# A change to a kernel

A Trainium2 kernel in raw Bass. Each change is traced through the code before it is run; then its result is given, and at the end why.

## The inputs

From the reference program:

~~~python
D_MODEL = 1024
BATCH = 1
SEQ = 256
DEPTH = 1
RET_HEADS = 8
RET_HEAD_DIM = 128
RET_WIDTH = RET_HEADS * RET_HEAD_DIM
RET_CHUNK = 128
ROPE_BASE = 10000.0
GN_EPS = 1e-5
POOL_WINDOWS = (2, 4, 8, 16)
POOL_GROUPS = len(POOL_WINDOWS)
POOL_WIDTH = D_MODEL
POOL_GROUP = POOL_WIDTH // POOL_GROUPS
N_BRANCHES = 2
IN_WIDTH = 4 * RET_WIDTH + POOL_WIDTH + N_BRANCHES * D_MODEL
N_EXPERTS = 32
TOP_K = 4
D_FF = D_MODEL
SWIGLU_ALPHA = 1.702
SWIGLU_LIMIT = 7.0
EXPERT_BLOCK = 128
PLE_DIM = 256
RMS_EPS = 1e-6
kernel_name = "hybrid_retention_pool_moe_block"
_drawn_inputs = setup_inputs
def setup_inputs(seed: int = 0) -> dict:
    key = jax.random.key(seed)
    ks = jax.random.split(key, 24)
    f32 = jnp.float32
    nrm = lambda k, shape, scale: jax.random.normal(k, shape, f32) * scale
    L = DEPTH
    return {
        "x": nrm(ks[0], (BATCH, SEQ, D_MODEL), 1.0),
        "p": nrm(ks[1], (DEPTH, BATCH, SEQ, PLE_DIM), 1.0),
        "positions": jnp.broadcast_to(jnp.arange(SEQ, dtype=jnp.int32)[None], (BATCH, SEQ)),
        "g_mix_norm": 1.0 + nrm(ks[2], (L, D_MODEL), 0.05),
        "w_in": nrm(ks[3], (L, D_MODEL, IN_WIDTH), D_MODEL ** -0.5),
        "g_ret_norm": 1.0 + nrm(ks[4], (L, RET_WIDTH), 0.05),
        "w_pool": nrm(ks[5], (L, POOL_GROUPS, POOL_GROUP, POOL_GROUP), POOL_GROUP ** -0.5),
        "pool_scale": 1.0 + nrm(ks[6], (L, POOL_WIDTH), 0.05),
        "w_branch": nrm(ks[7], (L, N_BRANCHES, RET_WIDTH, D_MODEL), RET_WIDTH ** -0.5),
        "w_out": nrm(ks[8], (L, D_MODEL, D_MODEL), D_MODEL ** -0.5),
        "g_ffn_norm": 1.0 + nrm(ks[9], (L, D_MODEL), 0.05),
        "w_router": nrm(ks[10], (L, D_MODEL, N_EXPERTS), D_MODEL ** -0.5),
        "b_router": nrm(ks[11], (L, N_EXPERTS), 0.01),
        "w_gate_up": nrm(ks[12], (L, N_EXPERTS, D_MODEL, 2 * D_FF), D_MODEL ** -0.5),
        "b_gate_up": nrm(ks[13], (L, N_EXPERTS, 2 * D_FF), 0.01),
        "w_down": nrm(ks[14], (L, N_EXPERTS, D_FF, D_MODEL), D_FF ** -0.5),
        "b_down": nrm(ks[15], (L, N_EXPERTS, D_MODEL), 0.01),
        "g_ple_norm": 1.0 + nrm(ks[16], (L, D_MODEL), 0.05),
        "w_ple_gate": nrm(ks[17], (L, D_MODEL, D_MODEL), D_MODEL ** -0.5),
        "w_ple_proj": nrm(ks[18], (L, PLE_DIM, D_MODEL), PLE_DIM ** -0.5),
        "g_final": 1.0 + nrm(ks[19], (D_MODEL,), 0.05),
    }
def setup_inputs(seed=0):
    import zlib
    import numpy as np
    out = dict(_drawn_inputs(seed))
    spreads = {}
    factors = {'b_gate_up': 8.0, 'b_down': 8.0, 'g_ple_norm': 7.371}
    for name, (base, spread) in spreads.items():
        noise = np.random.default_rng([zlib.crc32(name.encode()), seed]).standard_normal(out[name].shape)
        drawn = base * np.exp(spread * noise) if base else spread * noise
        out[name] = __import__('jax').numpy.asarray(drawn.astype(out[name].dtype))
    for name, factor in factors.items():
        out[name] = (out[name] * factor).astype(out[name].dtype)
    return out
~~~

## The kernel

This version passes the check below. Parts that the changes do not touch are left out, as marked.

~~~python
from contextlib import ExitStack
import concourse.bass as bass
from concourse import mybir
F32 = mybir.dt.float32
F32R = mybir.dt.float32r
I32 = mybir.dt.int32
ALU = mybir.AluOpType
ACT = mybir.ActivationFunctionType
AX = mybir.AxisListType
P = 128
SEQ, D = 256, 1024
TILES = SEQ // P
KD = D // P
HEADS = 8
N_EXPERTS, TOP_K = 32, 4
WINDOWS = (2, 4, 8, 16)
BLOCK = 64
# ... lines 18 to 25 left out
N = 512
COLUMN_BLOCKS = [0, 1, 2, 3, 4, 5, 8, 9, 6, 7, 10, 11, 12, 13]
POOL_AFTER = 12
MIXER_SLOTS = 6
POOL_CHUNK = 2 * POOL_AFTER
BRANCH, OUT = len(COLUMN_BLOCKS), len(COLUMN_BLOCKS) + 4
MIXER_BLOCKS = OUT + 2
MIXER_CHUNKS = 2 * MIXER_BLOCKS + 1
PARTS = 4
# ... lines 35 to 41 stand in the diff
RING = (0, 1, 2, 4, 5, 3)
BIGS = len(RING)
FINE_RING = (0, 1, 2, 3, 4, 5, 8, 9, 10, 11, 6, 7)
EXTRAS = 6
ALL_USED = FINE + (PAIRS - 1) * PER_PAIR
PLE_BLOCK = MIXER_BLOCKS
def chunk_of(piece):
    c = piece // 2
# ... lines 50 to 55 left out
ONES = TRI + P
IOTA = ONES + P
# ... lines 58 to 65 stand in the diff
    def __init__(self, sem, tag):
# ... lines 67 to 73 stand in the diff
        self.act_ready = sem(tag + "_act_ready")
        self.act_xposed = sem(tag + "_act_xposed")
        self.actT_ready = sem(tag + "_actT_ready")
        self.os_ready = sem(tag + "_os_ready")
        self.sw_ready = sem(tag + "_sw_ready")
        self.swt_done = sem(tag + "_swt_done")
        self.st_ready = sem(tag + "_st_ready")
# ... lines 81 to 84 left out
        self.order = sem(tag + "_order")
# ... lines 86 to 90 left out
        self.start, self.per_turn, self.before = self.n, per_turn, self.n
# ... lines 92 to 97 left out
def build(nc, t):
    ctx = ExitStack()
    with ctx:
        def sem(name):
            return ctx.enter_context(nc.semaphore(name))
        def sb(name, shape, over=None, before=0):
            views = []
            if over:
                with ExitStack() as freed:
                    if before:
                        freed.enter_context(nc.sbuf_tensor(name + "_before", [P, before], F32))
                    for n, part in over:
                        views.append(freed.enter_context(nc.sbuf_tensor(n, part, F32R)))
            return [ctx.enter_context(nc.sbuf_tensor(name, shape, F32))] + views
        ring, w_split = sb("ring", [P, SLOTS, SLOT], (("w_split", [P, PIECES, 2, PIECE]),), MIXER_SLOTS * SLOT)
        x, = sb("x", [P, TILES, D])
        transposed = [P, KD, SEQ]
        xn, over_xn = sb("xn", [P, TILES, D], (("over_xn", transposed),))
        hT, over_hT = sb("hT", transposed, (("over_hT", transposed),))
        B = [sb(f"B{i}", [P, 2048], ((f"over_B{i}", transposed),)) for i in range(9)]
        over_B2, over_B3, over_B4, over_B5 = (B[i][1] for i in (2, 3, 4, 5))
        B = [buffers[0] for buffers in B]
# ... lines 120 to 125 stand in the diff
        mergedT_parts = (over_B5, over_xn)
        ps = ctx.enter_context(nc.psum_tensor("ps", [P, 8, N], F32))
        ident = const[:, IDENT:IDENT + P]
        tri = const[:, TRI:TRI + P]
        ones = const[:, ONES:ONES + P]
        def rows(buf, width=D):
# ... lines 132 to 149 left out
        hg_rows = B[6][0:KD // 2, 3 * P:5 * P]
# ... lines 151 to 154 left out
        nsin = B[8][:, 4 * P:5 * P].rearrange("p (t f) -> p t f", t=TILES)
# ... lines 156 to 163 stand in the diff
        onehot, weighted = (B[3][:, i:i + SEQ].rearrange("p (t s) -> p t s", t=TILES) for i in (256, 512))
        p_in = B[3][:, 768:1280].rearrange("p (t n) -> p t n", t=TILES)
        pT = B[3][:, 1280:1792].rearrange("p (c s) -> p c s", c=2)
        EP = N_EXPERTS + 2
        at = [0]
        def piece(n):
            at[0] += n
            return B[4][:, at[0] - n:at[0]]
# ... lines 172 to 174 left out
        logit = piece(TILES * 36).rearrange("p (t e) -> p t e", t=TILES)
        marked = piece(TILES * 36).rearrange("p (t e) -> p t e", t=TILES)
        top = piece(TILES * 8).rearrange("p (t e) -> p t e", t=TILES)
        mask = piece(TILES * N_EXPERTS).rearrange("p (t e) -> p t e", t=TILES)
        mask_flat = mask.rearrange("p t e -> p (t e)")
        expo = piece(TILES * N_EXPERTS).rearrange("p (t e) -> p t e", t=TILES)
        counts = piece(N_EXPERTS)[0:1, :].bitcast(I32)
# ... lines 182 to 189 stand in the diff
        ple = rows(B[7])
        b_down = B[8][0:N_EXPERTS, 0:D]
        g_final = B[8][:, D:2 * D]
        result = rows(B[0])
        ple_gate = B[1][:, :].rearrange("p (h t n) -> p h t n", h=2, t=TILES)
        pos, ss, rstd, neg, tot = (small[:, 2 * i:2 * i + 2] for i in range(5))
        ss_half = small[:, 10:10 + 2 * TILES].rearrange("p (n t) -> p n t", n=2)
# ... lines 197 to 202 stand in the diff
        extra_loaded = [sem(f"extra_loaded{i}") for i in range(EXTRAS)]
# ... lines 204 to 206 left out
        hT_hi, ypT_hi, yrT_hi, mT_hi = map(sem, ("hT_hi", "ypT_hi", "yrT_hi", "mT_hi"))
        pool_projected = sem("pool_projected")
        pos_cast, vec_psum, vecs_read = map(sem, ("pos_cast", "vec_psum", "vecs_read"))
        angles_ready, sin_ready = sem("angles_ready"), sem("sin_ready")
        ss_ready, xn_ready, xT_psum, hT_ready = map(sem, ("ss_ready", "xn_ready", "xT_psum", "hT_ready"))
        hT_first, logitT_psum, logitT_ready = map(sem, ("hT_first", "logitT_psum", "logitT_ready"))
        gate_first_tile, half_squares, scaled = map(sem, ("gate_first_tile", "half_squares", "scaled"))
# ... lines 214 to 216 left out
        rotated, qkT_psum, qkT_ready, kz_ready = map(sem, ("rotated", "qkT_psum", "qkT_ready", "kz_ready"))
        ret_psum, scores_ready, kv_ready, ret_read = map(sem, ("ret_psum", "scores_ready", "kv_ready", "ret_read"))
        square_in, squared, sig_g = sem("square_in"), sem("squared"), sem("sig_g")
        pool_psum, mixT_ready, ypT_ready = map(sem, ("pool_psum", "mixT_ready", "ypT_ready"))
        yret_ready, yrT_psum, yrT_ready = map(sem, ("yret_ready", "yrT_psum", "yrT_ready"))
        branch_read, mT_psum, mT_ready, x_ready = map(sem, ("branch_read", "mT_psum", "mT_ready", "x_ready"))
        logits_psum, exp_in, exp_ready = map(sem, ("logits_psum", "exp_in", "exp_ready"))
        mask_ready, comb_ready, route_psum, route_ready = map(sem, ("mask_ready", "comb_ready", "route_psum", "route_ready"))
        bias_psum, bias_read, ple_read = map(sem, ("bias_psum", "bias_read", "ple_read"))
        pT_psum, pT_ready, ple_psum = sem("pT_psum"), sem("pT_ready"), sem("ple_psum")
        gate_sig, out_ready = sem("gate_sig"), sem("out_ready")
        first = ExpertSemaphores(sem, "first")
        more = ExpertSemaphores(sem, "more")
# ... lines 230 to 302 left out
        left_body = {n: sem(f"left_body_{n}") for n in ("sp", "pe", "act", "dve")}
        def more_pairs(name, eng, body, skipped, before=None):
# ... lines 305 to 321 left out
        def _(sp):
            def load(c, src, k):
                if c >= MIXER_SLOTS:
                    former = c - MIXER_SLOTS
                    if former == POOL_CHUNK:
                        sp.wait_ge(pool_projected, 4)
                    else:
                        sp.wait_ge(lo_ready, 2 * (former - (former > POOL_CHUNK)) + 2)
                dst = ring[:, c % MIXER_SLOTS, :].rearrange("p (k n) -> p k n", k=k)
                sp.dma_start(dst, src).then_inc(mixer_loaded[c % MIXER_SLOTS], 16)
            for i in range(TILES):
                sp.dma_start(x[:, i, :], t["x"][0, i * P:(i + 1) * P, :]).then_inc(x_loaded[i], 16)
            for i, g in enumerate((t["g_mix_norm"], t["g_ret_norm"], t["pool_scale"], t["g_ffn_norm"], t["g_ple_norm"])):
                sp.dma_start(vec_rows[KD * i:KD * (i + 1), :], g[0].rearrange("(k p) -> k p", p=P)).then_inc(vec_loaded, 16)
            sp.dma_start(hg_rows, t["g_ffn_norm"][0].rearrange("(m q) -> m q", q=2 * P)).then_inc(vec_loaded, 16)
            sp.dma_start(pos_int, t["positions"][0].rearrange("(i p) -> i p", p=P)).then_inc(vec_loaded, 16)
# ... lines 338 to 357 left out
            def load_fine(f):
# ... lines 359 to 366 left out
                sp.dma_start(fine_slot(f), w).then_inc(fine_signal(f), 16)
            def load_big(s, q, e):
# ... lines 369 to 374 left out
                sp.dma_start(big_slot(q), w).then_inc(s.loaded[RING[q % BIGS]], 16)
            def load_early(f):
                former = MIXER_CHUNKS - 1 - (MIXER_CHUNKS - 1 - f) % MIXER_SLOTS
                sp.wait_ge(lo_ready, 2 * (former - 1) + 2)
                load_fine(f)
            def load_after_piece(f):
                piece = PARTS * MIXER_BLOCKS - 1 - (PARTS * MIXER_BLOCKS - 1 - (fine_unit(f) - MIXER_SLOTS)) % PIECES
                sp.wait_ge(piece_used, piece + 1)
                load_fine(f)
            load_early(5)
            sp.wait_ge(piece_used, PARTS * (BRANCH + 3))
# ... lines 386 to 388 left out
            sp.wait_ge(branch_read, 3)
            load_fine(16)
# ... lines 391 to 398 stand in the diff
            load_early(4)
# ... lines 400 to 402 left out
            sp.wait_ge(logitT_psum, 1)
            load_fine(14)
            for q in range(3):
                sp.wait_ge(used, 2 * q + 2)
                load_big(first, q, 2 + q % 2)
            for f in range(SLOTS + EXTRAS, FINE):
                sp.wait_ge(used, f - SLOTS - EXTRAS + 7)
                load_fine(f)
            for q in range(3, BIGS):
                sp.wait_ge(used, SLOTS + EXTRAS + 2 * (q - 3) + 2)
                load_big(first, q, 2 + q % 2)
            for q in range(BIGS, PER_PAIR):
                sp.wait_ge(used, FINE + q - BIGS + 1)
                load_big(first, q, 2 + q % 2)
            with sp.Fori(2, PAIRS) as pair:
                for q in range(PER_PAIR):
                    sp.wait_ge(used, PER_PAIR * pair + q + FINE - PER_PAIR - BIGS + 1)
                    load_big(first, q, 2 * pair + q % 2)
            def body(j, e, low):
                for q in range(PER_PAIR):
                    if q >= BIGS:
                        sp.wait_ge(more.chunk_used, PER_PAIR * j + q - BIGS + 1)
                    load_big(more, q, e)
                sp.wait_ge(more.pair_done, j + 1)
            def skipped():
                for s in range(BIGS):
                    sp.sem_inc(more.loaded[s], 32)
            sp.wait_ge(route_ready, 1)
            more_pairs("sp", sp, body, skipped, before=(used, ALL_USED))
            w_gate = t["w_ple_gate"][0].rearrange("(k p) n -> p k n", p=P)
            for n in range(2):
                for half in range(2):
                    at = 2 * n + half
                    sp.wait_ge(used, ALL_USED - BIGS + at // 2 + 1)
                    sp.dma_start(ring[:, at, :].rearrange("p (k n) -> p k n", k=4),
                                 w_gate[:, 4 * half:4 * half + 4, n * N:(n + 1) * N]).then_inc(mixer_loaded[at], 16)
            for i in range(TILES):
                sp.wait_ge(scaled, i + 1)
                sp.wait_ge(out_ready, i + 1)
                sp.dma_start(t["y"][0, i * P:(i + 1) * P, :], result[:, i, :]).then_inc(stored, 16)
            sp.wait_ge(stored, 16 * TILES)
        @block.tensor
        def _(pe):
            def mm(out, lhsT, rhs, start, stop):
                return pe.matmul(out, lhsT, rhs, start=start, stop=stop, skip_group_check=True)
# ... lines 448 to 470 left out
            def project(block, parts, n_bank, ready=None):
                for part in range(PARTS):
                    if ready:
                        pe.wait_ge(*ready(part))
                    pe.wait_ge(lo_ready, PARTS * block + part + 1)
                    products(PARTS * block + part, part, 0, parts, n_bank)
                    products(PARTS * block + part, part, 1, parts, n_bank).then_inc(piece_used, 1)
            def project_by_tile(block, parts, n_bank, first_done):
                for part in range(PARTS):
                    pe.wait_ge(lo_ready, PARTS * block + part + 1)
                    last = products(PARTS * block + part, part, 0, parts, n_bank)
# ... lines 482 to 491 stand in the diff
            for j in range(2):
                transpose_bank(x, 4 + j, j, xT_psum)
            pe.wait_ge(vec_loaded, 16 * 7)
            pe.transpose(ps[:, 0, 0:5 * KD], vec_rows, ident[0:5 * KD, 0:5 * KD])
            for j in range(2):
                pe.transpose(ps[:, 0, 48 + 4 * j:52 + 4 * j], hg_rows[:, j::2], ident[0:KD // 2, 0:KD // 2])
# ... lines 498 to 592 left out
            for unit in range(4):
# ... lines 594 to 597 left out
                if unit == 0:
                    pe.wait_ge(ypT_ready, KD)
# ... lines 600 to 603 left out
            for turn in range(4):
                half, n = turn // 2, turn % 2
                for which in range(2):
                    part, piece = 2 * half + which, PARTS * OUT + 2 * turn + which
                    pe.wait_ge(mT_ready, part + 1)
                    pe.wait_ge(lo_ready, piece + 1)
                    products(piece, part, 0, mergedT_parts, 2 * n)
                    products(piece, part, 1, mergedT_parts, 2 * n).then_inc(piece_used, 1)
# ... lines 612 to 620 left out
            pe.wait_ge(router_loaded, 32)
            for c in range(KD):
                if c < 4:
                    pe.wait_ge(hT_first, c + 1)
                if c >= 4 and c % 2 == 0:
                    pe.wait_ge(hT_ready, KD + c // 2 - 1)
                last = mm(ps[0:N_EXPERTS, 0, 0:SEQ], w_router[:, c, :], hT[:, c, :], c == 0, c == KD - 1)
            last.then_inc(logitT_psum, 1)
            pe.wait_ge(logitT_ready, 1)
            for i in range(TILES):
# ... lines 631 to 641 stand in the diff
                    for i in range(TILES):
                        for b in range(2):
                            k = 4 * b + c
                            last = mm(ps[:, 6 + b, c * P:(c + 1) * P],
# ... lines 646 to 655 left out
            def gate_up(s, pair):
                per = blocks_of(s, pair, False)
                for c in range(KD):
                    if c % 4 == 0:
                        pe.wait_ge(s.hg_ready, 2 * pair + 1 + c // 4)
# ... lines 661 to 664 left out
            def act_to_width(s, pair):
                for half in range(2):
                    pe.wait_ge(s.act_ready, 2 * pair + half + 1)
# ... lines 668 to 670 left out
            def down(s, pair, bank=4):
                per = blocks_of(s, pair, True)
                for c in range(KD):
                    if c % 4 == 0:
                        pe.wait_ge(s.actT_ready, 2 * pair + 1 + c // 4)
# ... lines 676 to 685 left out
            def scatter(s, pair):
                pe.wait_ge(s.st_ready, pair + 1)
                pe.wait_ge(s.os_ready, pair + 1)
                for i in range(4):
                    n, tile = i // 2, i % 2
# ... lines 691 to 697 stand in the diff
                    for i in range(TILES):
                        last = pe.transpose(ps[:, 4, c * SEQ + i * P:c * SEQ + (i + 1) * P],
                                            p_in[:, i, c * P:(c + 1) * P], ident)
                last.then_inc(pT_psum, 1)
# ... lines 702 to 709 stand in the diff
                    last.then_inc(ple_psum, 1)
            def route_rest():
                pe.wait_ge(comb_ready, 1)
                pe.wait_ge(first.hg_ready, 2 * (REST_PAIR + 2))
                for i in range(TILES):
                    pe.transpose(ps[0:N_EXPERTS, 7, i * P:(i + 1) * P], comb[:, i, 0:N_EXPERTS], ident)
                for i in range(TILES):
                    last = mm(ps[0:1, 7, SEQ:SEQ + N_EXPERTS], ones[:, 0:1], mask[:, i, :], i == 0, i == TILES - 1)
# ... lines 718 to 729 stand in the diff
                gate_up(first, pair)
                if not is_first:
                    scatter(first, pair - 1)
                    scatter_weights(first, pair)
                    act_to_width(first, pair)
                    if not is_last:
                        pe.wait_ge(first.acc_done, 4 * pair - 2)
                        gather(first, pair + 1)
                else:
                    gather(first, 1)
                    scatter_weights(first, 0)
                    act_to_width(first, 0)
                if is_last:
                    pe.wait_ge(first.acc_done, 4 * pair - 2)
# ... lines 744 to 758 stand in the diff
                pair_steps(pair)
            pair_steps(PAIRS - 1, is_last=True)
            pe.wait_ge(first.acc_done, 4 * (PAIRS - 1))
            scatter(first, PAIRS - 1)
            def body(j, e, low):
                pe.wait_ge(first.acc_done, 4 * PAIRS)
                gather(more, j)
# ... lines 766 to 771 left out
                pe.wait_ge(more.pair_done, j + 1)
# ... lines 773 to 785 left out
            def step(ins):
                own[0] += 1
                ins.then_inc(mean_square, 1)
                pool.wait_ge(mean_square, own[0])
# ... lines 790 to 805 left out
        def _(act_eng):
            e = act_eng
            e.dma_start(const[:, 0:EARLY], t["const"][:, 0:EARLY]).then_inc(early_loaded, 16)
            split = [0]
            def split_hi(end):
                for p in range(split[0], end):
# ... lines 812 to 815 left out
                    nc.scalar.copy(w_split[:, p % PIECES, 0, :], piece_of(p)).then_inc(hi_ready, 1)
# ... lines 817 to 825 left out
            split_hi(1)
# ... lines 827 to 832 stand in the diff
                if i:
# ... lines 834 to 838 left out
            def copies_qk(n):
                for j in range(4):
                    e.wait_ge(qkT_psum, 4 * n + j + 1)
                    nc.scalar.copy((qT, kT)[n][:, 2 * j:2 * j + 2, :], bank_cols(4 + j, 2)).then_inc(qkT_ready, 1)
# ... lines 843 to 849 left out
            def read_kv(g):
                e.wait_ge(ret_psum, 5 * g + 3)
                nc.scalar.copy(kv, ps[:, 6, :]).then_inc(kv_ready, 1)
            for j in range(4):
# ... lines 854 to 859 stand in the diff
            e.wait_ge(rotated, 8)
# ... lines 861 to 863 left out
            def silu_block(j):
                n = j % 2
                split_hi(ahead(j))
                e.wait_ge(piece_used, PARTS * (j + 1))
# ... lines 868 to 873 stand in the diff
            silu_block(9)
# ... lines 875 to 877 left out
            read_block(10, gates[0], ACT.Sigmoid)
# ... lines 879 to 884 stand in the diff
            high(ypoolT_parts, pool_projected, 0, G_POOL, ypT_hi)
# ... lines 886 to 888 left out
            for j in range(4):
                split_hi(ahead(BRANCH + 2) if j < 2 else ahead(OUT))
# ... lines 891 to 902 stand in the diff
                nc.scalar.activation(hT[:, c, :], ps[:, 4 + c // 2, (c % 2) * SEQ:(c % 2 + 1) * SEQ], ACT.Copy,
# ... lines 904 to 915 left out
            def sigmoid(s, pair):
                e.wait_ge(s.gate_ready, pair + 1)
                nc.scalar.activation(sig, gate, ACT.Sigmoid, scale=ALPHA).then_inc(s.sig_ready, 1)
            def read_actT(s, pair):
                for half in range(2):
                    e.wait_ge(s.act_xposed, 2 * pair + half + 1)
                    nc.scalar.copy(B[2][:, half * N:(half + 1) * N], ps[:, half, :]).then_inc(s.actT_ready, 1)
            def read_down(s, pair, bank=4):
# ... lines 924 to 957 stand in the diff
            split_hi(PARTS * PLE_BLOCK + PARTS)
# ... lines 959 to 992 left out
        def _(dve):
            ve = nc.vector
            counts_of = {}
            order = [vec_order]
            def step(ins, s=None):
                s = s or order[0]
                c = counts_of.setdefault(id(s), Count())
                ins.then_inc(s, 1)
                c.n += 1
                dve.wait_ge(s, c.value())
# ... lines 1003 to 1011 left out
            def post(ins, s):
# ... lines 1013 to 1055 left out
            for j in range(4):
# ... lines 1057 to 1059 left out
                for i in range(TILES):
                    src = heads4(ps[:, 2 * n + i, :])
                    step(ve.tensor_tensor(rot_a.rearrange("p (h f) -> p h f", f=64),
                                          ps[:, 2 * n + i, :].rearrange("p (h f) -> p h f", f=64),
                                          per_head(cos[:, i, :], 8), ALU.mult))
                    step(ve.tensor_tensor(heads4(rot_b)[:, :, 0, :], src[:, :, 1, :], per_head(nsin[:, i, :], 4), ALU.mult))
                    step(ve.tensor_tensor(heads4(rot_b)[:, :, 1, :], src[:, :, 0, :], per_head(sin[:, i, :], 4), ALU.mult), read_dve)
                    step(ve.tensor_tensor(dst[:, i, n * N:(n + 1) * N], rot_a, rot_b, ALU.add), rotated)
# ... lines 1068 to 1073 stand in the diff
            def decay_scores(g):
                for c in range(TILES):
                    dve.wait_ge(ret_psum, 5 * g + c + 1)
                    step(ve.tensor_tensor(scoresT[:, c, 0:N], ps[:, 4 + c, :],
                                          const[:, DMAT + g * N:DMAT + (g + 1) * N], ALU.mult), scores_ready)
            def read_ret(g):
# ... lines 1080 to 1082 left out
                step(ve.tensor_tensor(cross.rearrange("p (h f) -> p h f", f=P), bank_cols(7, 4),
                                      across(const[:, XI + 4 * g:XI + 4 * g + 4], P), ALU.mult))
                step(ve.tensor_tensor(ret[:, 1, g * N:(g + 1) * N], cross, ps[:, 5, :], ALU.add), ret_read)
            def silu(j):
                n = j % 2
                for i in range(TILES):
# ... lines 1089 to 1094 stand in the diff
            read_ret(0)
# ... lines 1096 to 1117 left out
            for unit in range(4):
# ... lines 1119 to 1132 left out
                if unit >= 2:
                    for j in (2 * unit - 4, 2 * unit - 3):
                        dve.wait_ge(mT_hi, j + 1)
                        post(ve.tensor_tensor(mergedT_parts[1][:, 2 * j:2 * j + 2, :], bank_cols(4 + j, 2),
                                              mergedT_parts[0][:, 2 * j:2 * j + 2, :].bitcast(F32), ALU.subtract), mT_ready)
# ... lines 1138 to 1142 left out
            for j in range(2, 4):
# ... lines 1144 to 1149 stand in the diff
            dve.wait_ge(logitT_psum, 1)
            step(ve.tensor_copy(logitT, ps[0:N_EXPERTS, 0, 0:SEQ]), logitT_ready)
            dve.wait_ge(rstd_ready, 3)
            dve.wait_ge(logits_psum, 1)
            for i in range(TILES):
                step(ve.scalar_tensor_tensor(logit[:, i, 0:N_EXPERTS], ps[:, 6, i * N_EXPERTS:(i + 1) * N_EXPERTS],
                                             rstd[:, i:i + 1], b_router, ALU.mult, ALU.add))
# ... lines 1157 to 1173 left out
            def read_route():
                dve.wait_ge(route_psum, 2)
                step(ve.tensor_copy(combT, ps[0:N_EXPERTS, 7, 0:SEQ]))
                step(ve.tensor_copy(count_f, ps[0:1, 7, SEQ:SEQ + N_EXPERTS]))
                step(ve.tensor_copy(counts, count_f))
                step(ve.tensor_reduce(count_top_f, count_f, AX.X, ALU.max))
                step(ve.tensor_copy(count_top, count_top_f), route_ready)
# ... lines 1181 to 1205 left out
            def activate(s, pair):
                step(ve.scalar_tensor_tensor(up, up, 1.0, gate, ALU.add, ALU.mult))
                dve.wait_ge(s.sig_ready, pair + 1)
                for half in range(2):
                    columns = slice(half * N, (half + 1) * N)
                    step(ve.tensor_tensor(gate[:, columns], up[:, columns], sig[:, columns], ALU.mult), s.act_ready)
            def read_weights(s, pair):
                dve.wait_ge(s.swt_done, pair + 1)
                step(ve.tensor_copy(scatterT, ps[:, 2, 0:SEQ]), s.st_ready)
            def accumulate(s, pair):
                for i in range(4):
                    dve.wait_ge(s.scattered, 4 * pair + i + 1)
# ... lines 1218 to 1240 stand in the diff
                        z = x[:, tile, n * N:(n + 1) * N]
                        step(ve.tensor_tensor(z, z, ps[:, SUM_BANKS[i], :], ALU.add), bias_read)
            make_onehot(first, (0, 1))
            softmax()
            read_gather(first, 0)
# ... lines 1246 to 1252 stand in the diff
                    for s, n in turn.items():
                        own(s).enter(pair - begin, n)
# ... lines 1255 to 1261 stand in the diff
            accumulate(first, PAIRS - 1)
            more_turn = per_turn(more, more.order)
# ... lines 1264 to 1269 stand in the diff
                clamp(more, j)
                activate(more, j)
                read_weights(more, j)
                accumulate(more, j)
                dve.sem_inc(more.pair_done, 1)
                for s, n in more_turn.items():
                    assert own(s).n == n, (s, own(s).n, n)
            def skipped():
                for s, n in more_turn.items():
                    dve.sem_inc(s, n)
                dve.sem_inc(more.pair_done, 1)
# ... lines 1281 to 1305 left out
def constants():
# ... lines 1307 to 1313 left out
    c[:, IOTA:DMAT] = np.arange(1, DMAT - IOTA + 1)
    scale = float(P) ** -0.5
    log_gamma = np.log1p(-np.exp2(-5.0 - np.arange(HEADS)))
    for h in range(HEADS):
        d = r[None, :] - r[:, None]
        c[:, DMAT + h * P:DMAT + (h + 1) * P] = np.where(d >= 0, np.exp(log_gamma[h] * np.maximum(d, 0)) * scale, 0)
# ... lines 1320 to 1326 stand in the diff
        m = ((lag >= 0) & (lag < w)) / np.minimum(pos + 1, w)[None, :] - np.eye(SEQ)
        at = POOLM + 3 * P * i
        c[:, at:at + P], c[:, at + P:at + 2 * P], c[:, at + 2 * P:at + 3 * P] = m[:P, :P], m[:P, P:], m[P:, P:]
    return c
_INS = ["x", "p", "positions", "g_mix_norm", "w_in", "g_ret_norm", "w_pool", "pool_scale", "w_branch", "w_out",
        "g_ffn_norm", "w_router", "b_router", "w_gate_up", "b_gate_up", "w_down", "b_down", "g_ple_norm",
        "w_ple_gate", "w_ple_proj", "g_final"]
def kernel(**inputs):
# ... lines 1335 to 1341 stand in the diff
               for n, a in arrays.items()}
    tensors["y"] = nc.dram_tensor("out_y", (1, SEQ, D), F32, kind="ExternalOutput").ap()
    build(nc, tensors)
    return run_bass_kernel_spmd(nc, [arrays], core_ids=[0]).results[0]["out_y"]
~~~

## The check

Each version is built for the chip and then run in the instruction-level simulator with its race detector on. The run must end, and the outputs must be finite and agree with the reference within bounds. A version can fail by a data race, a semaphore race, a deadlock, NaN or inf, wrong values, a read of memory that it has not written, or a refusal by the build. The simulator fills memory that was never written with NaN and refuses most reads of bytes that still belong to an earlier tile.

## Change 1, to the kernel above

~~~diff
--- before.py
+++ after.py
@@ -35,7 +35,7 @@
 PIECE = 2 * N
 PIECES = 6
 PAIRS = N_EXPERTS // 2
-REST_PAIR = PAIRS // 2
+EMBED_PAIR, REST_PAIR = PAIRS // 4, PAIRS // 2
 BIG = 2 * SLOT
 FINE_UP, FINE = 2 * KD, 3 * KD
 BIG_UP, PER_PAIR = KD, KD + KD // 2
@@ -58,8 +58,8 @@
 DMAT = IOTA + BLOCKS_MAX * BLOCK + BLOCK
 ZETA = DMAT + HEADS * P
 XI = ZETA + HEADS
-SEL = XI + HEADS
-POOLM = SEL + P
+EYE = XI + HEADS
+POOLM = EYE + N_EXPERTS
 N_CONST = POOLM + 3 * len(WINDOWS) * P
 G_MIX, G_RET, G_POOL, G_FFN, G_PLE, G_HG = (KD * i for i in range(6))
 class ExpertSemaphores:
@@ -67,7 +67,7 @@
         self.onehot_ready = sem(tag + "_onehot_ready")
         self.gathered = sem(tag + "_gathered")
         self.hg_ready = sem(tag + "_hg_ready")
-        self.bias_loaded = sem(tag + "_bias_loaded")
+        self.sel_ready = sem(tag + "_sel_ready")
         self.gate_ready = sem(tag + "_gate_ready")
         self.up_read = sem(tag + "_up_read")
         self.sig_ready = sem(tag + "_sig_ready")
@@ -120,6 +120,9 @@
         const, = sb("const", [P, N_CONST])
         vecs, = sb("vecs", [P, 6 * KD])
         small, = sb("small", [P, 64])
+        router, = sb("router", [P, (KD + 1) * N_EXPERTS])
+        bias_split = ctx.enter_context(nc.sbuf_tensor("bias_split", [P, 2 * D], F32R))
+        sel = ctx.enter_context(nc.sbuf_tensor("sel", [P, P], F32R))
         hT_parts = (over_hT, over_xn)
         ypoolT_parts = (over_B4, over_B2)
         yretT_parts = (over_B3, over_hT)
@@ -156,8 +159,9 @@
         scratch = B[8][:, D:2 * D]
         hg = B[0][:, 0:D].rearrange("p (k s) -> p k s", k=KD)
         gate, up, sig = B[0][:, D:2 * D], B[1][:, 0:D], B[1][:, D:2 * D]
-        bias_rows = B[5][0:2, :]
-        bias_rows_first = B[0][0:2, :]
+        bias_raw = B[5][0:2 * N_EXPERTS, :]
+        bias_all = bias_split[0:2 * N_EXPERTS, :]
+        bias_lo = bias_split[N_EXPERTS:2 * N_EXPERTS, :]
         actT = B[2][:, 0:D].rearrange("p (k s) -> p k s", k=KD)
         slot_rows = B[2][:, D:2 * D]
         scatterT = B[3][:, 0:SEQ]
@@ -182,8 +186,8 @@
         count_f = piece(N_EXPERTS)[0:1, :]
         count_top = piece(1)[0:1, :].bitcast(I32)
         count_top_f = piece(1)[0:1, :]
-        w_router = piece(KD * N_EXPERTS).rearrange("p (k e) -> p k e", k=KD)
-        b_router = piece(N_EXPERTS)
+        w_router = router[:, 0:KD * N_EXPERTS].rearrange("p (k e) -> p k e", k=KD)
+        b_router = router[:, KD * N_EXPERTS:]
         logitT = piece(SEQ)[0:N_EXPERTS, :]
         assert at[0] <= 2048
         w_proj = B[6][:, :].rearrange("p (c n) -> p c n", c=2)
@@ -197,6 +201,7 @@
         mean, var, exponent = (small[:, i:i + 16] for i in (16, 32, 48))
         x_loaded = [sem(f"x_loaded{i}") for i in range(TILES)]
         vec_loaded, early_loaded, const_loaded = map(sem, ("vec_loaded", "early_loaded", "const_loaded"))
+        bias_loaded, bias_hi, bias_ready = map(sem, ("bias_loaded", "bias_hi", "bias_ready"))
         router_loaded, late_loaded = sem("router_loaded"), sem("late_loaded")
         p_loaded, proj_loaded, stored = map(sem, ("p_loaded", "proj_loaded", "stored"))
         vec_order = sem("vec_order")
@@ -391,8 +396,6 @@
             load_early(2)
             load_early(3)
             sp.wait_ge(branch_read, 4)
-            for row in range(2):
-                sp.dma_start(bias_rows_first[row:row + 1, :], t["b_gate_up"][0, row:row + 1, :]).then_inc(first.bias_loaded, 16)
             load_fine(17)
             sp.wait_ge(mT_psum, 4)
             load_fine(13)
@@ -482,10 +485,10 @@
                 last.then_inc(first_done, 1)
                 for part in range(PARTS):
                     products(PARTS * block + part, part, 1, parts, n_bank).then_inc(piece_used, 1)
-            def up_bias(s, pair, banks=range(4), rows=bias_rows):
-                pe.wait_ge(s.bias_loaded, 32 * pair + 32)
+            def up_bias(s, pair, banks=range(4)):
+                pe.wait_ge(s.sel_ready, pair + 1)
                 for n in banks:
-                    mm(ps[:, n, :], const[0:2, SEL:SEL + P], rows[:, n * N:(n + 1) * N], True, False)
+                    mm(ps[:, n, :], sel[0:2 * N_EXPERTS, :], bias_all[:, n * N:(n + 1) * N], True, False)
             pe.wait_ge(early_loaded, 16)
             for i in range(TILES):
                 pe.wait_ge(x_loaded[i], 16)
@@ -631,11 +634,11 @@
                 last = pe.transpose(ps[:, 6, i * N_EXPERTS:(i + 1) * N_EXPERTS], logitT[:, i * P:(i + 1) * P],
                                     ident[0:N_EXPERTS, 0:N_EXPERTS])
             last.then_inc(logits_psum, 1)
-            up_bias(first, 0, range(0, 3), bias_rows_first)
+            up_bias(first, 0, range(0, 3))
             pe.wait_ge(mask_ready, 1)
             mm(ps[:, 4, 0:2 * N_EXPERTS], tri, mask_flat, True, False)
             mm(ps[:, 4, N_EXPERTS:2 * N_EXPERTS], ones, mask[:, 0, :], False, True).then_inc(route_psum, 1)
-            up_bias(first, 0, range(3, 4), bias_rows_first)
+            up_bias(first, 0, range(3, 4))
             def gather(s, pair):
                 pe.wait_ge(s.onehot_ready, pair + 1)
                 for c in range(KD // 2):
@@ -691,7 +694,8 @@
                     mm(ps[:, SUM_BANKS[i], :], scatterT[:, tile * P:(tile + 1) * P],
                        slot_rows[:, n * N:(n + 1) * N], True, True).then_inc(s.scattered, 1)
             def project_ple():
-                pe.wait_ge(first.os_ready, REST_PAIR + 1)
+                pe.wait_ge(first.os_ready, EMBED_PAIR + 1)
+                pe.wait_ge(first.hg_ready, 2 * (EMBED_PAIR + 2))
                 pe.wait_ge(p_loaded, 16)
                 pe.wait_ge(proj_loaded, 16)
                 for c in range(2):
@@ -702,8 +706,6 @@
                 pe.wait_ge(pT_ready, 1)
                 for i in range(4):
                     n, tile = i // 2, i % 2
-                    if i == 1:
-                        pe.wait_ge(route_ready, 1)
                     for c in range(2):
                         last = mm(ps[:, SUM_BANKS[i], :], pT[:, c, tile * P:(tile + 1) * P],
                                   w_proj[:, c, n * N:(n + 1) * N], c == 0, c == 1)
@@ -718,12 +720,14 @@
                 last.then_inc(route_psum, 1)
             def output_bias():
                 pe.wait_ge(late_loaded, 32)
+                pe.wait_ge(first.os_ready, REST_PAIR + 1)
                 for i in range(4):
                     n, tile = i // 2, i % 2
-                    pe.wait_ge(ple_read, i + 1)
+                    if i == 1:
+                        pe.wait_ge(route_ready, 1)
                     mm(ps[:, SUM_BANKS[i], :], combT[:, tile * P:(tile + 1) * P], b_down[:, n * N:(n + 1) * N],
                        True, True).then_inc(bias_psum, 1)
-            def pair_steps(pair, is_first=False, is_last=False, has_rest=False):
+            def pair_steps(pair, is_first=False, is_last=False, has_rest=False, has_embedding=False):
                 if not is_first:
                     pe.wait_ge(first.st_ready, pair)
                     up_bias(first, pair)
@@ -744,15 +748,20 @@
                 elif not is_first:
                     pe.wait_ge(first.acc_done, 4 * pair)
                 down(first, pair, 6 if is_last else 4)
+                if has_embedding:
+                    project_ple()
+                    pe.wait_ge(ple_read, 4)
                 if has_rest:
                     route_rest()
-                    project_ple()
                     output_bias()
                     pe.wait_ge(bias_read, 4)
             pe.wait_ge(xn_ready, TILES)
             gather(first, 0)
             pair_steps(0, is_first=True)
-            with pe.Fori(1, REST_PAIR) as pair:
+            with pe.Fori(1, EMBED_PAIR) as pair:
+                pair_steps(pair)
+            pair_steps(EMBED_PAIR, has_embedding=True)
+            with pe.Fori(EMBED_PAIR + 1, REST_PAIR) as pair:
                 pair_steps(pair)
             pair_steps(REST_PAIR, has_rest=True)
             with pe.Fori(REST_PAIR + 1, PAIRS - 1) as pair:
@@ -827,6 +836,8 @@
             high(hT_parts, xT_psum, 0, G_MIX, hT_hi, 4, range(4, KD))
             split_hi(4)
             e.dma_start(const[:, EARLY:], t["const"][:, EARLY:]).then_inc(const_loaded, 16)
+            for part in range(2):
+                e.dma_start(bias_raw[part * N_EXPERTS:(part + 1) * N_EXPERTS, :], t["b_gate_up"][0]).then_inc(bias_loaded, 16)
             split_hi(ahead(-1))
             for i in range(TILES):
                 e.wait_ge(x_loaded[i], 16)
@@ -854,6 +865,8 @@
                 split_hi(ahead(j))
             e.wait_ge(rstd_ready, 1)
             read_block(4, v, ACT.Copy)
+            e.wait_ge(bias_loaded, 32)
+            nc.scalar.copy(bias_all, bias_raw).then_inc(bias_hi, 1)
             copies_qk(0)
             read_block(5, v, ACT.Copy)
             copies_qk(1)
@@ -868,6 +881,7 @@
                 for i in range(TILES):
                     nc.scalar.activation(silu_g[:, i, n * N:(n + 1) * N], ps[:, 2 * n + i, :], ACT.Sigmoid,
                                          scale=rstd[:, i:i + 1]).then_inc(sig_g, 1)
+            e.wait_ge(bias_ready, 1)
             silu_block(8)
             e.wait_ge(ret_read, 1)
             read_kv(1)
@@ -879,6 +893,8 @@
             for j in range(4):
                 e.wait_ge(pool_psum, j + 1)
                 nc.scalar.copy(mixedT[:, 2 * j:2 * j + 2, :], bank_cols(4 + j, 2)).then_inc(mixT_ready, 1)
+            e.dma_start(w_router, t["w_router"][0].rearrange("(k p) n -> p k n", p=P)).then_inc(router_loaded, 16)
+            e.dma_start(b_router, t["b_router"].to_broadcast([P, N_EXPERTS])).then_inc(router_loaded, 16)
             e.dma_start(b_down, t["b_down"][0]).then_inc(late_loaded, 16)
             e.dma_start(g_final, t["g_final"].unsqueeze(0).to_broadcast([P, D])).then_inc(late_loaded, 16)
             read_block(11, gates[0], ACT.Sigmoid)
@@ -891,12 +907,7 @@
                 e.wait_ge(mT_psum, j + 1)
                 nc.scalar.copy(mergedT_parts[0][:, 2 * j:2 * j + 2, :], bank_cols(4 + j, 2)).then_inc(mT_hi, 1)
             e.wait_ge(branch_read, 4)
-            e.dma_start(w_router, t["w_router"][0].rearrange("(k p) n -> p k n", p=P)).then_inc(router_loaded, 16)
-            e.dma_start(b_router, t["b_router"].to_broadcast([P, N_EXPERTS])).then_inc(router_loaded, 16)
             e.dma_start(p_in, t["p"][0, 0].rearrange("(i p) n -> p i n", p=P)).then_inc(p_loaded, 16)
-            def load_bias(s, experts):
-                for h, ex in enumerate(experts):
-                    e.dma_start(bias_rows[h:h + 1, :], t["b_gate_up"][0, bass.ds(ex, 1), :]).then_inc(s.bias_loaded, 16)
             for c in range(4):
                 if c % 2 == 0:
                     e.wait_ge(xT_psum, 4 + c // 2 + 1)
@@ -924,34 +935,31 @@
                 e.wait_ge(s.chunk_used, used_after(s, pair, True))
                 nc.scalar.copy(slot_rows, two_banks(bank)).then_inc(s.os_ready, 1)
             sigmoid(first, 0)
-            load_bias(first, (2, 3))
             read_actT(first, 0)
             read_down(first, 0)
             def inner_pair(pair):
                 sigmoid(first, pair)
-                load_bias(first, (2 * pair + 2, 2 * pair + 3))
                 read_actT(first, pair)
                 read_down(first, pair)
             e.dma_start(w_proj, t["w_ple_proj"][0].rearrange("(c p) n -> p c n", p=P)).then_inc(proj_loaded, 16)
-            with e.Fori(1, REST_PAIR) as pair:
+            with e.Fori(1, EMBED_PAIR) as pair:
                 inner_pair(pair)
-            inner_pair(REST_PAIR)
+            inner_pair(EMBED_PAIR)
             e.wait_ge(pT_psum, 1)
             nc.scalar.copy(pT, bank_cols(4, 2)).then_inc(pT_ready, 1)
-            with e.Fori(REST_PAIR + 1, PAIRS - 1) as pair:
+            with e.Fori(EMBED_PAIR + 1, PAIRS - 1) as pair:
                 inner_pair(pair)
             sigmoid(first, PAIRS - 1)
             read_actT(first, PAIRS - 1)
             read_down(first, PAIRS - 1, 6)
             def body(j, ex, low):
                 e.wait_ge(first.scattered, 4 * PAIRS)
-                load_bias(more, (ex, ex))
                 sigmoid(more, j)
                 read_actT(more, j)
                 read_down(more, j)
                 e.wait_ge(more.pair_done, j + 1)
             def skipped():
-                for s, n in ((more.bias_loaded, 32), (more.sig_ready, 1), (more.actT_ready, 2), (more.os_ready, 1)):
+                for s, n in ((more.sig_ready, 1), (more.actT_ready, 2), (more.os_ready, 1)):
                     e.sem_inc(s, n)
             more_pairs("act", e, body, skipped)
             e.wait_ge(used, ALL_USED)
@@ -1068,6 +1076,8 @@
             dve.wait_ge(const_loaded, 16)
             split_lo(ahead(4))
             split_lo(ahead(5))
+            dve.wait_ge(bias_hi, 1)
+            step(ve.tensor_tensor(bias_lo, bias_raw[N_EXPERTS:, :], bias_lo.bitcast(F32), ALU.subtract), bias_ready)
             dve.wait_ge(qkT_psum, 8)
             k0 = k[:, 0, :].rearrange("p (h f) -> p h f", f=P)
             step(ve.tensor_tensor(k0, k0, across(const[:, ZETA:ZETA + HEADS], P), ALU.mult), kz_ready)
@@ -1089,6 +1099,11 @@
                     dve.wait_ge(sig_g, 2 * (j - 8) + i + 1)
                     z = silu_g[:, i, n * N:(n + 1) * N]
                     step(ve.scalar_tensor_tensor(z, ps[:, 2 * n + i, :], rstd[:, i:i + 1], z, ALU.mult, ALU.mult), read_dve)
+            def select_bias(s, experts):
+                for h, e in enumerate(experts):
+                    (step if h else post)(ve.tensor_scalar(sel[0:2 * N_EXPERTS, h * BLOCK:(h + 1) * BLOCK], ones[0:2 * N_EXPERTS, 0:BLOCK],
+                                                           const[0:2 * N_EXPERTS, bass.ds(e + EYE, 1)], None, ALU.mult),
+                                          s.sel_ready if h else order[0])
             split_lo(ahead(6))
             decay_scores(0)
             split_lo(ahead(7))
@@ -1144,6 +1159,7 @@
                 dve.wait_ge(xT_psum, 4 + j + 1)
                 post(ve.tensor_tensor(hT[:, 2 * j:2 * j + 2, :], bank_cols(4 + j, 2),
                                       across(vecs[:, G_FFN + 2 * j:G_FFN + 2 * j + 2], SEQ), ALU.mult), hT_ready)
+            select_bias(first, (0, 1))
             step(ve.memset(logit[:, :, N_EXPERTS:], BIG))
             step(ve.memset(comb[:, :, N_EXPERTS:], 0.0))
             step(ve.memset(rank[:, :, N_EXPERTS:], 0.0))
@@ -1218,23 +1234,26 @@
                     n, tile = i // 2, i % 2
                     z = x[:, tile, n * N:(n + 1) * N]
                     step(ve.tensor_tensor(z, z, ps[:, SUM_BANKS[i], :], ALU.add), s.acc_done)
-            def pair_steps(pair, is_first=False, is_last=False, has_rest=False):
+            def pair_steps(pair, is_first=False, is_last=False, has_rest=False, has_embedding=False):
                 if not is_last:
                     make_onehot(first, (2 * pair + 2, 2 * pair + 3))
                 make_weighted(first, (2 * pair, 2 * pair + 1))
                 clamp(first, pair)
+                if not is_last:
+                    select_bias(first, (2 * pair + 2, 2 * pair + 3))
                 activate(first, pair)
                 if not is_first:
                     accumulate(first, pair - 1)
                 read_weights(first, pair)
                 if not is_last:
                     read_gather(first, pair + 1)
-                if has_rest:
-                    read_route()
+                if has_embedding:
                     for i in range(4):
                         dve.wait_ge(ple_psum, i + 1)
                         n, tile = i // 2, i % 2
                         step(ve.tensor_copy(ple[:, tile, n * N:(n + 1) * N], ps[:, SUM_BANKS[i], :]), ple_read)
+                if has_rest:
+                    read_route()
                     for i in range(4):
                         dve.wait_ge(bias_psum, i + 1)
                         n, tile = i // 2, i % 2
@@ -1246,7 +1265,8 @@
             pair_steps(0, is_first=True)
             def per_turn(s, order_sem):
                 return {s.onehot_ready: 1, s.sw_ready: 1, s.gate_ready: 1, s.up_read: 1, s.acc_done: 4,
-                        s.act_ready: 2, s.hg_ready: 2, s.st_ready: 1, order_sem: 3 + 3 + 1}
+                        s.act_ready: 2, s.hg_ready: 2, s.st_ready: 1, s.sel_ready: 1,
+                        order_sem: 3 + 3 + 1 + 1}
             turn = per_turn(first, vec_order)
             def inner_pairs(begin, end):
                 with dve.Fori(begin, end) as pair:
@@ -1255,7 +1275,9 @@
                     pair_steps(pair)
                     for s in turn:
                         own(s).leave(end - begin)
-            inner_pairs(1, REST_PAIR)
+            inner_pairs(1, EMBED_PAIR)
+            pair_steps(EMBED_PAIR, has_embedding=True)
+            inner_pairs(EMBED_PAIR + 1, REST_PAIR)
             pair_steps(REST_PAIR, has_rest=True)
             inner_pairs(REST_PAIR + 1, PAIRS - 1)
             pair_steps(PAIRS - 1, is_last=True)
@@ -1264,6 +1286,7 @@
             def body(j, e, low):
                 for s, n in more_turn.items():
                     own(s).n, own(s).base = 0, j * n
+                select_bias(more, (e, e))
                 make_onehot(more, (e, e), (low, low + BLOCK))
                 make_weighted(more, (e, e), (low, low + BLOCK))
                 read_gather(more, j)
@@ -1320,7 +1343,7 @@
         c[:, ZETA + h] = np.exp(log_gamma[h] * (P - 1 - r)) * scale
         c[:, XI + h] = np.exp(log_gamma[h] * (r + 1))
     for h in range(2):
-        c[h, SEL + h * BLOCK:SEL + (h + 1) * BLOCK] = 1.0
+        c[h * N_EXPERTS:(h + 1) * N_EXPERTS, EYE:EYE + N_EXPERTS] = np.eye(N_EXPERTS)
     pos = np.arange(SEQ)
     for i, w in enumerate(WINDOWS):
         lag = pos[None, :] - pos[:, None]
@@ -1335,7 +1358,7 @@
     import numpy as np
     import concourse.bacc as bacc
     from concourse.bass_utils import run_bass_kernel_spmd
-    nc = bacc.Bacc("TRN2", target_bir_lowering=False, num_devices=1)
+    nc = bacc.Bacc("TRN2", target_bir_lowering=False, num_devices=1, dynamic_dma_scratch_size=1024)
     arrays = {f"in_{n}": np.ascontiguousarray(inputs[n]) for n in _INS}
     arrays["in_const"] = constants()
     tensors = {n[3:]: nc.dram_tensor(n, a.shape, mybir.dt.from_np(a.dtype), kind="ExternalInput").ap()
~~~

### Trace

1. Diff inventory, in order.
 - `EMBED_PAIR = 4`, `REST_PAIR = 8`.
 - Const: `SEL` (128 columns) becomes `EYE` (32 columns).
 - Semaphores: per-expert `bias_loaded` becomes `sel_ready`; global `bias_loaded`, `bias_hi`, `bias_ready` are new.
 - Buffers: `router` (288 fp32), `bias_split` (2048 F32R), `sel` (128 F32R). `bias_raw` is B[5] rows 0..63. `w_router` and `b_router` leave B[4].
 - SP: the first bias row loads are removed.
 - PE `up_bias`: K=64 matmul of `sel` by `bias_all` into banks 0..3.
 - PE `project_ple`: new `os_ready` and `hg_ready` thresholds, and its `route_ready` wait is removed. `output_bias`: `ple_read` waits removed, `os_ready` added, `route_ready` added at `i == 1`. The embedding moves to pair 4.
 - ACT: bias DMAs and hi copy, a `bias_ready` wait, router DMAs earlier, `load_bias` removed, `pT` copy at pair 4.
 - DVE: `bias_lo`, `select_bias`, per-turn counts, `ple` copies at pair 4.
 - Host: `EYE` contents, `dynamic_dma_scratch_size=1024`.

2. Space. Growth is 1152 + 8192 + 512 = 9856 bytes per partition, less 96*4 = 384 for const, so 9472. If the scratch goes from 16384 to 1024, 15360 bytes come free, a net gain of 5888. Every printed DMA is issued from SP or ACT, which do not use the software ring. The Pool lines are left out.

3. Bias values. Two DMAs put all 32 rows in partitions 0..31 and 32..63, for `bias_loaded` 32. `nc.scalar.copy(bias_all, bias_raw)` writes the rounded part to all 64 rows. DVE waits `bias_hi` 1 and replaces rows 32..63 with raw minus hi. Both SBUF inputs start at partition 32, hence one quadrant. `EYE` has ones at (e, e) and (32+e, e), so `sel` column s picks hi[e] + lo[e]. Rows 64..127 of `sel` are never read. Values are right.

4. Does the new DVE wait on `bias_hi` form a cycle? ACT raises it after `read_block(4, v, ...)`, before `copies_qk(0)`. DVE has issued `split_lo(ahead(5))` before it waits, and nothing ACT needs for the hi copy comes later on DVE in the printed lines. No cycle. ACT then waits `bias_ready` before `silu_block(8)`, apparently guarding reuse of B[5]; the `silu_g` view is left out.

5. `sel_ready` counts. `select_bias(first, (0, 1))` gives 1; DVE pair 0 gives 2; pair 14 gives 16. PE waits pair + 1: 1 for pair 0, 2 for pair 1, 16 for pair 15. DVE raises it before `read_weights`, whose `st_ready` PE also awaits, so no deadlock. The half h=0 goes through `post` on the order semaphore, one more increment per turn, matched by `3 + 3 + 1 + 1`. The Trainium skill's TensorE page calls the VectorE queue strict FIFO; the h=1 write follows h=0. The body of `post` is left out.

6. Can `sel` be overwritten while PE reads it? The DVE rewrite for pair + 1 follows `clamp(first, pair)`, which consumes the gate/up banks of `pair`. The `up_bias` matmuls for that pair precede `gate_up` on PE, and the skill says matmuls complete in program order. Closed, subject to `clamp`'s left-out waits. In `more`, body j likewise selects after the clamp of the previous body, and `skipped` adds `sel_ready` through `more_turn`.

7. Which are SUM_BANKS? `gather` of the next pair waits only `acc_done` 4*pair - 2, and `down` into 4, 5 waits 4*pair. So i=0, 1 are banks 6, 7 and i=2, 3 are banks 4, 5. At pair 4, `project_ple` waits `os_ready` 5, so banks 4, 5 are read, and `hg_ready` 12, so the gather of pair 5 has left 6, 7. The transposes into bank 4 are read before `pT_ready`. `pe.wait_ge(ple_read, 4)` closes the reads before pair 5. DVE raises `hg_ready` in `read_gather` before its `ple_psum` waits, and ACT copies `pT` after `inner_pair(EMBED_PAIR)`. This block is ordered.

8. Pair 8, `output_bias`. Banks: bank 6 is covered by `hg_ready` 20 in `route_rest`, bank 7 by `route_ready` at `i == 1`, banks 4, 5 by `os_ready` 9. The destinations are free.

9. Operands of the same matmul. It reads `combT[:, tile * P:(tile + 1) * P]`. Its writer is DVE `step(ve.tensor_copy(combT, ps[0:N_EXPERTS, 7, 0:SEQ]))` in `read_route`, after `route_psum` 2. What orders that write before the `i == 0` matmul? Before the change, `route_rest`, then `project_ple` with `pe.wait_ge(route_ready, 1)` at its `i == 1`, then `output_bias`: the wait preceded every `combT` read. The removed block took that wait along.

10. After the change, PE runs `route_rest` (last matmul raises `route_psum` to 2), waits `late_loaded` 32 and `os_ready` 9, then at `i = 0` skips the `if` and issues the matmul. `late_loaded` comes from DMAs of `b_down` and `g_final`. `os_ready` comes from ACT's `read_down(8)`, which follows `down(8)` and does not depend on `read_route`. `comb_ready` covers `comb`, the transpose's source, and `hg_ready` 20 precedes `read_route` on DVE. None follows the `combT` copy. Only `i = 1..3` stand behind `route_ready`.

11. Could timing hide it? ACT's copy of 1024 columns may delay PE past the DVE copy, but that is not an order. The write on DVE and the read on PE touch the same `combT` bytes with no semaphore path between them, which the race detector checks. If PE were early it would take whatever that region held; its view is left out.

12. Remaining places. `router` has its own storage, so the earlier ACT DMAs overwrite nothing, and PE still waits `router_loaded` 32. The Fori ranges 1..3, 5..7, 9..14 plus static 4 and 8 cover DVE and PE; ACT has 1..3, 4, 5..14.

13. Weighing. The bias path and the moved embedding close on their waits. The `i = 0` read of `combT` at pair 8 is unordered on every schedule, while stale or NaN contents would need PE to win. The forecast is a data race on `combT`.

Verdict before the run: it fails with a data race (chance of passing: 5 in 100).

### Result

The version failed with a data race.

~~~text
RaceCondition: Single-core race (core 0)
READ(B4) without proper synchronization with prior op WRITE(B4) which is DVE instruction #431, but this READ is only synchronized with DVE instructions through #430.
Prior Instruction I-5241 : DVE TensorCopy wait:S[route_psum]>=2 out=[dt.float32@B4_set:[[2048, 32], [1, 256]]] in=[dt.float32@ps_set+3584:[[4096, 32], [1, 256]]]  update:S[vec_order]++1
Current Instruction I-2730 :  PE Matmult wait:S[first_os_ready]>=9 out=[dt.float32@ps_set+3072:[[4096, 128], [1, 512]]] in=[dt.float32@B8_set:[[2048, 32], [1, 512]], dt.float32@B4_set:[[2048, 32], [1, 128]]] start_tensor_calc=True stop_tensor_calc=True tile_size=(32, 128) tile_position=(0, 0)  update:S[bias_psum]++1
~~~

## Trying a fix

Steps 9 and 10 found this: I-5241, DVE #431, is the `combT` copy, while matmul I-2730 at `i == 0` is ordered only through #430. Waiting `route_ready` 1 before the loop orders all four reads and still guards bank 7.

~~~diff
--- before.py
+++ after.py
@@ -722,8 +722,7 @@
                 pe.wait_ge(late_loaded, 32)
                 pe.wait_ge(first.os_ready, REST_PAIR + 1)
+                pe.wait_ge(route_ready, 1)
                 for i in range(4):
                     n, tile = i // 2, i % 2
-                    if i == 1:
-                        pe.wait_ge(route_ready, 1)
                     mm(ps[:, SUM_BANKS[i], :], combT[:, tile * P:(tile + 1) * P], b_down[:, n * N:(n + 1) * N],
                        True, True).then_inc(bias_psum, 1)
~~~

`route_ready` rises at the end of `read_route`, after the `combT` copy. DVE reaches it needing only `route_psum` 2 and earlier PE work, all issued before `output_bias`, so the earlier wait closes no cycle. No count or space changes. The remaining risk is a fault that the first one hid in pairs 9 to 15, in the `more` body or in the left-out tail; the printed counts there agree, so a pass is likely. Chance of passing: 88 in 100.

The patched version passed the check.

The run confirms that, under this check, no further fault stood behind the race; the patched version was not run on a chip. The patch cures the fault and keeps the whole change. It gives up the overlap of the `i == 0` matmul with the count copies that follow the `combT` copy. The forecast's "needing only" is too narrow: DVE also waits on ACT at `dve.wait_ge(s.sig_ready, pair + 1)`, which closes no cycle.

## Why change 1 failed

The deciding rule, from the Trainium skill's architecture overview, is that engines run in parallel and only a semaphore orders them. Before the change, the `route_ready` wait inside `project_ple`, which ran between `route_rest` and `output_bias`, stood before every `combT` read. A chip is exposed too: the matmul could read whatever the bytes of `combT` held before the copy. Whether the wait for ACT's copy hides this on a chip was not run.

The trace in hindsight. The forecast before the run was right, and steps 9 and 10 decided it. The space sum recounts to 9856 - 384 = 9472 against 15360, and the `sel_ready` counts hold at 1, 2 and 16. The message settles that `combT` lies in B4, which step 11 left open, and its output offset 3072 = 6 * 512 confirms bank 6 for turn 0, which step 7 inferred. The pass of the patched version supports the closings on space, the bias split and the moved embedding under this check. Step 4 rested on left-out lines for `silu_g`, step 5 for `post`, step 6 for `clamp`.

To carry over. When a block is moved out from between two others, list its waits and check that each operand read after it, not only each destination bank, is still ordered behind its writer by a semaphore path on every turn, the first included.
